# A change to a kernel

A Trainium2 kernel in Tile. Each change is traced through the code before it is run; then its result is given, and at the end why.

## The inputs

From the reference program:

~~~python
D_MODEL = 1024
BATCH = 1
SEQ = 1024
DEPTH = 1
DEC_BATCH = 1
DEC_SEQ = 64
PAST_LEN = 128
CHUNK = 64
HEAD_DIM = 64
N_HEADS_A = 8
N_HEADS_IDX = 4
IDX_DIM = 64
TOPK_MAX = 256
IDX_QBLK = CHUNK
IDX_SCALE = (IDX_DIM * N_HEADS_IDX) ** -0.5
N_HEADS_B = 8
BAND_CHUNKS = 8
REL_BACK = 128
REL_SIZE = REL_BACK + CHUNK
T5_BUCKETS = 32
T5_MAX_DIST = 128
D_FF = 2816
LN_EPS = 1e-5
NEG_INF = -1e30
WIDTH_A = N_HEADS_A * HEAD_DIM
WIDTH_B = N_HEADS_B * HEAD_DIM
IN_SIZES = (WIDTH_A, WIDTH_A, WIDTH_A, N_HEADS_IDX * IDX_DIM, IDX_DIM, N_HEADS_IDX,
            WIDTH_B, WIDTH_B, WIDTH_B, D_MODEL, D_MODEL)
N_IN = sum(IN_SIZES)
kernel_name = 'chunk_stream_dsa_band_hybrid'
_drawn_inputs = setup_inputs
def setup_inputs(seed: int = 0) -> dict:
    key = jax.random.key(seed)
    ks = jax.random.split(key, 24)
    f32 = jnp.float32
    beta = (8.0 * DEPTH) ** -0.25
    band = min(BAND_CHUNKS * CHUNK, PAST_LEN)
    def nrm(k, shape, scale):
        return jax.random.normal(k, shape, f32) * scale
    col_scale = jnp.concatenate([jnp.full((s,), beta if i in (2, 8) else 1.0, f32)
                                 for i, s in enumerate(IN_SIZES)])
    return {
        'x_prompt': nrm(ks[0], (BATCH, SEQ, D_MODEL), 1.0),
        'x_sample': nrm(ks[1], (DEC_BATCH, DEC_SEQ, D_MODEL), 1.0),
        'cache_k_a': nrm(ks[2], (DEPTH, DEC_BATCH, PAST_LEN, N_HEADS_A, HEAD_DIM), 1.0),
        'cache_v_a': nrm(ks[3], (DEPTH, DEC_BATCH, PAST_LEN, N_HEADS_A, HEAD_DIM), 1.0),
        'cache_kidx_a': nrm(ks[4], (DEPTH, DEC_BATCH, PAST_LEN, IDX_DIM), 1.0),
        'cache_k_b': nrm(ks[5], (DEPTH, DEC_BATCH, band, N_HEADS_B, HEAD_DIM), 1.0),
        'cache_v_b': nrm(ks[6], (DEPTH, DEC_BATCH, band, N_HEADS_B, HEAD_DIM), 1.0),
        't5_bias': nrm(ks[7], (N_HEADS_A, T5_BUCKETS), 0.5),
        'ln1_g': 1.0 + nrm(ks[8], (DEPTH, D_MODEL), 0.05),
        'ln1_b': nrm(ks[9], (DEPTH, D_MODEL), 0.02),
        'ffn1_wi': nrm(ks[10], (DEPTH, D_MODEL, 2 * D_FF), D_MODEL ** -0.5),
        'ffn1_wo': nrm(ks[11], (DEPTH, D_FF, D_MODEL), beta * D_FF ** -0.5),
        'ln2_g': 1.0 + nrm(ks[12], (DEPTH, D_MODEL), 0.05),
        'ln2_b': nrm(ks[13], (DEPTH, D_MODEL), 0.02),
        'w_in': nrm(ks[14], (DEPTH, D_MODEL, N_IN), D_MODEL ** -0.5) * col_scale,
        'rel_bias_b': nrm(ks[15], (DEPTH, N_HEADS_B, REL_SIZE), 0.5),
        'w_branch_a': nrm(ks[16], (DEPTH, WIDTH_A, D_MODEL), beta * WIDTH_A ** -0.5),
        'w_branch_b': nrm(ks[17], (DEPTH, WIDTH_B, D_MODEL), beta * WIDTH_B ** -0.5),
        'w_out': nrm(ks[18], (DEPTH, D_MODEL, D_MODEL), beta * D_MODEL ** -0.5),
        'ln3_g': 1.0 + nrm(ks[19], (DEPTH, D_MODEL), 0.05),
        'ln3_b': nrm(ks[20], (DEPTH, D_MODEL), 0.02),
        'ffn2_wi': nrm(ks[21], (DEPTH, D_MODEL, 2 * D_FF), D_MODEL ** -0.5),
        'ffn2_wo': nrm(ks[22], (DEPTH, D_FF, D_MODEL), beta * D_FF ** -0.5),
    }
def setup_inputs(seed=0):
    import zlib
    import numpy as np
    out = dict(_drawn_inputs(seed))
    spreads = {}
    factors = {'t5_bias': 4.072,
     'ln1_b': 2.735,
     'ln2_b': 2.719,
     'rel_bias_b': 6.227,
     'w_branch_b': 3.021,
     'ln3_b': 2.95}
    for name, (base, spread) in spreads.items():
        noise = np.random.default_rng([zlib.crc32(name.encode()), seed]).standard_normal(out[name].shape)
        drawn = base * np.exp(spread * noise) if base else spread * noise
        out[name] = jnp.asarray(drawn.astype(out[name].dtype))
    for name, factor in factors.items():
        out[name] = (out[name] * factor).astype(out[name].dtype)
    return out
~~~

## The kernel

This version passes the check below. Parts that the changes do not touch are left out, as marked.

~~~python
from contextlib import ExitStack
import numpy as np
import concourse.bass as bass
import concourse.tile as tile
from concourse import mybir
from concourse._compat import with_exitstack
import concourse._compat as _compat
def _quiet(msg, *args, **kwargs):
    pass
_compat.warn_once_per_call_stack = _quiet
_compat.log.warn_once_per_call_stack = _quiet
try:
    bass.log.warn_once_per_call_stack = _quiet
except Exception:
    pass
F32 = mybir.dt.float32
F32R = mybir.dt.float32r
BF = mybir.dt.bfloat16
F16 = mybir.dt.float16
I32 = mybir.dt.int32
U16 = mybir.dt.uint16
AF = mybir.ActivationFunctionType
OP = mybir.AluOpType
P = 128
D = 1024
KT = D // P
SEQ = 1024
DEC = 64
PAST = 128
NT = SEQ + DEC
NK = SEQ + PAST + DEC
TB = [384, 384, 320]
TO = [0, 384, 768]
DFF = 2816
NF = DFF // P
GROUPS = [3, 3, 4, 4, 4, 4]
RING = 5
HEADS = 8
TOPK = 256
TOPK_S = (PAST + DEC) // 4
ALPHA = float(2.0 ** 0.25)
EPS = 1e-5
GATES_B, GATES_A = [2,4,3,3],[0,0,0]
UNITS = (((0, 1), (2, 3)), ((4, 5), (6, 7)), ((8,),))
BANKS_S = 3
BANKS_T = 5 - BANKS_S
WH = 2.0
WP = 1.0
WD = 2.0
LEAD = 400.0
AGAIN = 4000.0
SLACK = 1500.0
EARLY = 3
NEG = -1e30
BIG = 3e38
def token_cols(b):
    if b < 2:
        return [(0, TO[b], TB[b])]
    return [(0, TO[2], SEQ - TO[2]), (SEQ - TO[2], SEQ + PAST, DEC)]
class Stream:
    def __init__(self, gen, rate):
        self.gen, self.rate, self.credit, self.done = gen, rate, 0.0, False
    def step(self):
        if not self.done:
            try:
                next(self.gen)
            except StopIteration:
                self.done = True
    def tick(self):
        self.credit += self.rate
        while self.credit >= 1.0 and not self.done:
            self.credit -= 1.0
            self.step()
    def finish(self):
        while not self.done:
            self.step()
def halves(x):
    return x.bitcast(U16).rearrange("p (n two) -> p n two", two=2)
def is_ap(x):
    return isinstance(x, bass.AP)
class Timed:
    def __init__(self, plan, name, real):
        self._plan, self._name, self._real = plan, name, real
    def __getattr__(self, op):
        real, plan, name = getattr(self._real, op), self._plan, self._name
        def call(*args, **kw):
            r = real(*args, **kw)
            aps = [x for x in args if is_ap(x)]
            outs, ins = aps[:1], aps[1:]
            for k, x in kw.items():
                if is_ap(x):
                    (outs if k in ("out", "accum_out") else ins).append(x)
            plan.count(name, op, outs, ins, args, kw)
            return r
        return call
class Plan:
    LAT = 130.0
    def __init__(self, nc):
        self.t = dict(pe=0.0, act=0.0, dve=0.0, pool=0.0, sync=0.0)
        self.wr, self.rd, self.queues, self.last = {}, {}, {e: {} for e in ("act", "dve", "pool", "pe", "any")}, 0.0
        self.dma, self.table = 0.0, 0
        self.tensor, self.scalar = Timed(self, "pe", nc.tensor), Timed(self, "act", nc.scalar)
        self.vector, self.gpsimd = Timed(self, "dve", nc.vector), Timed(self, "pool", nc.gpsimd)
        self.sync = Timed(self, "sync", nc.sync)
    TABLES = {AF.Exp: 1, AF.Silu: 2, AF.Sqrt: 3, AF.Sigmoid: 4}
    def cost(self, e, op, outs, ins, args, kw):
        n = outs[0].free_size()
        if e == "pe":
            if op == "transpose":
                return max(27, 0.833 * n)
            return (max(256, n) if ins[0].dtype == F32R else max(384, 4 * n)) / 2.4 + 2.5
        psum = any(x.space == bass.MemoryType.PSUM for x in ins)
        if e == "act":
            t = self.TABLES.get(args[2])
            load = t is not None and t != self.table
            self.table = t or self.table
            extra = (is_ap(kw.get("bias")) or is_ap(kw.get("scale"))) + ("accum_out" in kw)
            return (51 if psum else 93) + 0.833 * n + 93 * extra + 1283 * load
        if e == "dve":
            if op == "memset":
                return 8 + n
# ... lines 122 to 128 stand in the diff
    @staticmethod
    def region(x):
        step, size = x.ap[0][0], mybir.dt.size(x.dtype)
        if x.space == bass.MemoryType.DRAM or not step:
            return 0, 1 << 40, 0, 1 << 40
        p, lo = divmod(x.offset, step)
        return p, p + x.ap[0][1], lo * size, (lo + 1 + sum((n - 1) * st for st, n in list(x.ap)[1:])) * size
    def after(self, e, aps, writes=False):
        t = 0.0
        for x in aps:
            k = x.tensor.name
            for d in (self.wr, self.rd) if writes else (self.wr,):
                if k in d:
                    p0, p1, lo, hi = self.region(x)
                    for (q0, q1, l, h), end, by in d[k]:
                        if p0 < q1 and q0 < p1 and lo < h and l < hi:
                            t = max(t, end + (0.0 if by == e and (e == "pe" or writes) else self.LAT))
        return t
    @staticmethod
    def note(d, k, r, end, e, same):
        old = d.get(k, ())
        d[k] = [x for x in old if not (r[0] <= x[0][0] and x[0][1] <= r[1] and r[2] <= x[0][2] and x[0][3] <= r[3]
                                       and (same is None or x[2] == same) and x[1] <= end)] + [(r, end, e)]
    def count(self, e, op, outs, ins, args, kw):
        dma = op == "dma_start"
        start = max(self.t[e], self.after(e, ins), self.after(e, outs, True))
        if dma:
            self.t[e] = start + (1038 if e == "pool" else 60)
            self.dma = max(self.dma, start + 1400) + 4 * outs[0].size() / 360.0
            e, end = "dma", self.dma + 300
        else:
            end = self.t[e] = start + self.cost(e, op, outs, ins, args, kw)
            self.last = end
        for x in ins:
            self.note(self.rd, x.tensor.name, self.region(x), end, e, e)
        for x in outs:
            self.note(self.wr, x.tensor.name, self.region(x), end, e, None)
    def follow(self, new, old):
        x = [(end, e) for d in (self.wr, self.rd) for _, end, e in d.get(old, ())]
        if x:
            self.rd[new] = [((0, 1 << 40, 0, 1 << 40),) + max(x)]
    def done_with(self, name):
        return max((x[1] for d in (self.wr, self.rd) for x in d.get(name, ())), default=0.0) + self.LAT
    def task(self, e, queue, fn, deps=(), prio=5, gate=None, reads=(), at=0.0, when=None, slack=0.0):
        t = Task()
        t.some = e if isinstance(e, tuple) else ()
        e = "any" if t.some else e
        t.e, t.fn, t.deps, t.prio, t.gate, t.reads, t.at, t.when, t.end = e, fn, list(deps), prio, gate, reads, at, when, None
        t.slack = slack
        self.queues[e].setdefault(queue, []).append(t)
        return t
    def chain(self, name, gen, prio=9):
        def go(prev):
            x = next(gen, None)
            if x is None:
                return
            if isinstance(x, list):
                prev = [self.task(e, name, fn, prev, prio) for e, fn in x]
                x = next(gen)
            e, at = x if isinstance(x, tuple) else (x, 0.0)
            t = self.task(e, name, None, prev, prio, None, (), at)
            t.fn = lambda: go([t])
        go([])
    def start(self, t):
        if any(d.end is None for d in t.deps) or (t.gate is not None and not t.gate()):
            return None
        reads = t.reads() if callable(t.reads) else t.reads
        r = max([t.at, t.when() if t.when else 0.0, self.after("any" if t.some else t.e, reads)] + [d.end + self.LAT for d in t.deps])
        if t.some:
            t.e = min(t.some, key=lambda x: max(r, self.t[x[0]]) + x[1])[0]
        return max(r + LEAD, self.t["pe"]) if t.e == "pe" else max(r, self.t[t.e])
    def advance(self, idle=False):
        some = False
        while True:
            best, now = None, self.t["pe"]
            for e, qs in self.queues.items():
                for name, q in qs.items():
                    if not q:
                        continue
                    s = self.start(q[0])
                    if s is None or (s > now and not idle):
                        continue
                    key = (s + q[0].slack, q[0].prio)
                    if best is None or key < best[0]:
                        best = (key, s, q)
# ... lines 214 to 249 left out
def tile_trunk(ctx, tc, a):
# ... lines 251 to 298 left out
    def free_slot():
        free = [t for t in slots if t not in holder or holder[t] in finished]
        return min(free, key=lambda t: holder.get(t, -1)) if free else None
# ... lines 302 to 352 left out
    def add(ap, fn, cols=1024, pool=False, blocks=(0, 1, 2)):
# ... lines 354 to 362 left out
    def add_joint(items, before=None, after=None, cols=1024, pool=False, drop=()):
# ... lines 364 to 410 left out
    def layer_norm(b, Y, ACC, gi, tmp, put, room=None):
# ... lines 412 to 465 left out
        def root():
            r = z["r"] = tmp.tile([P, 4], F32, name="rstd", tag="rstd", bufs=3)
            for m, c in parts:
                nc.scalar.activation(r[:m, c], z["v"][:m, c], AF.Sqrt, bias=epst[:m])
# ... lines 470 to 481 left out
        def scale(k):
# ... lines 483 to 488 left out
        for k in range(KT):
            if room is None:
                t1 = plan.task("dve", f"ln_n{b}", lambda k=k: scale(k), [t_bc], 3)
# ... lines 492 to 496 left out
    def last_norm(d, b, Y, ACC, tmp, room, put):
# ... lines 498 to 525 left out
        def squares(k):
# ... lines 527 to 531 left out
            if EARLY < k < KT - 1:
                z["tr"] = plan.task(shared(n), "z_r", lambda e: rest(k, e),
                                    [z["t", k - 1], z["t", k]] + ([z["tr"]] if k > EARLY + 1 else []), 3, None, [Y[k, b]])
# ... lines 535 to 568 left out
        def root():
            nc.scalar.activation(z["q"][:m, :4], z["q"][:m, :4], AF.Sqrt, bias=epst[:m])
# ... lines 571 to 580 left out
        t_d = plan.task("pe", "z", begin, [z["tr"]], 1, two)
# ... lines 582 to 599 left out
    def put_split(X, alloc, keep=None):
        def put(k, b, y, bias, t0):
            n = TB[b]
            def plus_bias(e, out):
                if e == "act":
                    nc.scalar.activation(out, y[:, :n], AF.Identity, bias=bias)
                else:
                    nc.vector.tensor_scalar(out, y[:, :n], bias, None, op0=OP.add)
# ... lines 608 to 618 left out
            def lo(e):
                x = X[k, b]
                if keep is None:
                    nc.vector.scalar_tensor_tensor(x[:, 1, :n], y[:, :n], bias, x[:, 0, :n].bitcast(F32),
# ... lines 623 to 817 left out
    def start():
        roles.update(mm=[0, 1, 2, 3, 4], ln=[5, 6, 7])
        zero, p = G1.tmp.tile([P, 512], BF, name="zero", tag="silu", bufs=5), bank("ln")
# ... lines 821 to 850 left out
    Z, A = Bag(), Bag()
# ... lines 852 to 906 left out
    def index_scores():
        zp, KIW, KH, QI, WI = Z.zp, Z.KIW, Z.KH, Z.QI, Z.WI
        for t0 in range(0, 9, 4):
# ... lines 910 to 913 left out
            for t in range(t0, min(9, t0 + 4)):
                m = P if t < 8 else DEC
                nc.scalar.activation(WI[:m, t, :], p[:m, (t - t0) * P + 64:(t - t0) * P + 68], AF.Copy,
                                     scale=1.0 / 16.0)
        Z.rl, Z.ix, Z.at, Z.have = 0, 0, 0, set()
        Z.sc = Z.left.tile([P, 2, SEQ], F32, name="sc")
        for i in (8, 2, 3, 4, 5, 6, 7):
            scores_of(i)
    def scores_of(i):
        zp, KH, QI, WI = Z.zp, Z.KH, Z.QI, Z.WI
        m, n, base = shape_of(i)
        box = Bag()
        for c0 in range(0, n, 512):
            for h in range(4):
                def piece(c0=c0, h=h, b=Bag()):
                    cn = min(512, n - c0)
                    def qk():
                        Z.ix += 1
                        b.p = bank("ix")
                        kk, qc = slice(base + c0, base + c0 + cn), slice(i * P, i * P + m)
                        for y in range(2):
                            nc.tensor.matmul(b.p[:m, :cn], QI[h][:, qc], KH[:, y, kk], start=y == 0, stop=y == 1)
                    def relu():
                        Z.ix -= 1
                        Z.rl += 1
                        b.r = Z.left.tile([P, 512], F32, name="rl", tag="rl", bufs=2)
                        nc.scalar.activation(b.r[:m, :cn], b.p[:m, :cn], AF.Relu)
                    def add_in():
                        Z.rl -= 1
                        if c0 == 0 and h == 0:
                            box.sc = Z.sc[:, Z.at % 2]
                            Z.at += 1
                        sc = box.sc
                        if h == 0:
                            nc.vector.tensor_scalar(sc[:m, c0:c0 + cn], b.r[:m, :cn], WI[:m, i, h:h + 1], 0.0,
                                                    op0=OP.mult, op1=OP.add)
                        else:
                            nc.vector.scalar_tensor_tensor(sc[:m, c0:c0 + cn], b.r[:m, :cn], WI[:m, i, h:h + 1],
                                                           sc[:m, c0:c0 + cn], op0=OP.mult, op1=OP.add)
                        if h == 3 and c0 + cn == n:
                            if i < 8:
                                nc.vector.memset(sc[:64, n - 64:n], NEG)
                            nc.gpsimd.dma_start(sc_d[:m, i * SEQ:i * SEQ + n], sc[:m, :n])
                            Z.have.add(i)
                            for c in list(TOPKS):
                                if Z.have.issuperset(TOPKS[c][0]):
                                    plan.chain("topk" + c, topk(c, TOPKS.pop(c)), 6.0)
                    t1 = plan.task("pe", "iqk", qk, [Z.cached], 5, lambda: Z.ix < 5, [QI[h], KH],
                                   when=bank_of("ix"))
                    t2 = plan.task("act", "irelu", relu, [t1], 5, lambda: Z.rl < 2)
                    plan.task("dve", "iadd", add_in, [t2], 5, None, [WI])
                piece()
    TOPKS = dict(a=((7, 8), (6,)), b=((4, 3), (5, 2)))
    def begin_scores():
        assert holder["i1"] in finished
        close("keep1")
        mk = pool(open_("mk"), "mk")
        A.mk = {i: mk.tile([P, shape_of(i)[1]], BF, name=f"mk{i}") for i in (8, 2, 3, 4, 5, 6, 7)}
        Z.left = pool(open_("idx2"), "idx2")
        A.sc = A.sel.tile([P, 2, SEQ + PAST + DEC], F32, name="scores", tag="w_i1")
        A.junk = A.sel.tile([P, SEQ], BF, name="junk")
        roles.update(mm=[0, 1, 2], ix=[3, 4, 5, 6, 7])
        index_scores()
    jobs.append(begin_scores)
    add_gates(2 - 1)
    jobs.append(lambda: slots.pop("i0"))
    add_gates(1)
    def to_attention():
        finish_streams()
        plan.until(lambda: not plan.busy("iqk", "irelu", "iadd"))
        assert holder["i0"] in finished
        close("idx")
        close("idx2")
        roles.update(mm=[0, 1], s=[2, 3, 4][:BANKS_S], t=[4, 5, 6][BANKS_S - 2:], o=[7])
        Z.zp = ap_ = A.p = pool(open_("att"), "att")
        A.tp = pool(open_("band"), "band")
        A.far = A.tp.tile([P, 448], BF, name="far")
        nc.gpsimd.memset(A.far, 0.0)
        nc.gpsimd.memset(A.far[64:, :64], NEG)
    jobs.append(to_attention)
    def topk(c, batches):
        for batch in batches:
# ... lines 996 to 1002 stand in the diff
            all_ = A.sc[:, "ab".index(c)]
# ... lines 1004 to 1028 stand in the diff
                m, n, _ = shape_of(i)
# ... lines 1030 to 1037 stand in the diff
            for j, i, m, n, x, mask in sc:
                k = TOPK if i < 8 else TOPK_S
                nc.vector.tensor_scalar(mask, x, 0.0, 0.0, op0=OP.is_ge, op1=OP.add, accum_out=cnt[:m, j:j + 1])
                nc.vector.tensor_scalar(sg[:, j:j + 1], cnt[:, j:j + 1], float(k), 2.0, op0=OP.is_ge, op1=OP.mult)
                yield "dve"
            nc.vector.tensor_scalar(sg, sg, -1.0, None, op0=OP.add)
            nc.vector.tensor_tensor(kp, sg, cc, op=OP.mult)
            nc.vector.tensor_tensor(kp, kp, dd, op=OP.add)
            def magnitude(j, m, x):
                nc.vector.tensor_scalar(x, x, sg[:m, j:j + 1], 0.0, op0=OP.mult, op1=OP.max)
            for j, i, m, n, x, mask in sc:
                magnitude(j, m, x)
                yield "dve"
                nc.vector.tensor_copy(mask.bitcast(U16), halves(x)[:, :, 1])
                yield "dve"
# ... lines 1053 to 1062 stand in the diff
                key = mask.bitcast(U16)
                magnitude(j, m, x)
                yield "dve"
                nc.vector.scalar_tensor_tensor(key, key, Th[:m, j:j + 1], halves(x)[:, :, 0],
                                               op0=OP.is_equal, op1=OP.mult)
                yield "dve"
            yield from search(16)
            load()
            yield "dve"
            nc.vector.tensor_scalar(ih, Th, 65536.0, None, op0=OP.mult)
            nc.vector.tensor_copy(il, t)
            nc.vector.tensor_tensor(ih, ih, il, op=OP.bitwise_or)
            nc.vector.tensor_tensor(T, ih.bitcast(F32), sg, op=OP.mult)
            yield "dve", plan.t["pe"] + AGAIN
            for j, i, m, n, x, mask in sc:
                k = TOPK if i < 8 else TOPK_S
                yield "dve"
                nc.vector.tensor_scalar(mask, x, T[:m, j:j + 1], 0.0, op0=OP.is_gt, op1=OP.add,
                                        accum_out=cnt[:m, j:j + 1])
                yield "dve"
                nc.vector.tensor_scalar(cnt[:, j:j + 1], cnt[:, j:j + 1], -1.0, float(k), op0=OP.mult, op1=OP.add)
                yield "dve"
                nc.vector.tensor_scalar(x, x, T[:m, j:j + 1], None, op0=OP.is_equal)
                yield "dve"
                cum = A.junk.bitcast(F16)[:m, :n]
                nc.vector.tensor_tensor_scan(cum, x, x, 0.0, op0=OP.add, op1=OP.max)
                nc.vector.scalar_tensor_tensor(x, cum, cnt[:m, j:j + 1], x, op0=OP.is_le, op1=OP.mult)
                yield "dve"
                nc.vector.tensor_scalar(x, x, 1.0, -NEG, op0=OP.subtract, op1=OP.mult)
                yield "dve"
                nc.vector.scalar_tensor_tensor(mask, mask, -NEG, x, op0=OP.mult, op1=OP.add)
                yield "dve"
    pairs = {}
    def new_pair(br, p):
        def go():
            plan.until(lambda: len(A.open) < 2)
            ap_ = A.p
            t = Bag()
            t.k = ap_.tile([P, 2, NK], F32R, name="k2", tag="k2", bufs=2)
            t.q = ap_.tile([P, 2, NT], F32R, name="q2", tag="q2", bufs=2)
            t.ql = ap_.tile([P, NT], F32R, name="ql", tag="ql", bufs=2)
            t.v = ap_.tile([P, 10, 256], F32R, name="v2", tag="v2", bufs=2)
            t.bt = ap_.tile([P, 2, 256], F32, name="bt", tag="bt", bufs=2)
            z, users = new_z()
            kc = z[:, :2 * PAST].rearrange("p (x c) -> p x c", x=2)
            nc.sync.dma_start(t.bt.rearrange("p h c -> p (h c)"), bt_d[br][:, p * 512:(p + 1) * 512])
            nc.sync.dma_start(kc[:, 0], a["ckT"][br * 512 + p * P:br * 512 + (p + 1) * P])
            nc.sync.dma_start(kc[:, 1], a["cv"][br * P:(br + 1) * P, p * P:(p + 1) * P])
            t.vs, t.ready = [], []
            put_k(t, [(0, SEQ, PAST)], kc[:, 0], users)
            hi, lo = put_v(t, 8, P, kc[:, 1:2, :])
            t1 = plan.task("act", "vhi", hi, (), 3, None, [z])
            t2 = plan.task("dve", "vlo", lo, [t1], 3)
            t.vs += [t1, t2]
            users += [t1, t2]
            pairs[br, p] = t
        return go
    HALF = [(slice(h * 64, h * 64 + 64), slice(64 - h * 64, 128 - h * 64)) for h in range(2)]
    zs = []
    def new_z():
        if len(zs) > 1:
            plan.until(lambda: all(t.end is not None for t in zs[-2]))
        zs.append([])
        return A.p.tile([P, 384], F32, name="z", tag="z", bufs=2), zs[-1]
    def put_k(t, cols, z, users):
        n = sum(m for _, _, m in cols)
        for h, (mine, other) in enumerate(HALF):
            def hi(e, mine=mine, h=h):
                for c, k, m in cols:
                    if e == "act":
                        nc.scalar.activation(t.k[mine, h, k:k + m], z[mine, c:c + m], AF.Copy)
                    else:
                        nc.vector.tensor_copy(t.k[mine, h, k:k + m], z[mine, c:c + m])
            def lo(e, mine=mine, other=other, h=h):
                for c, k, m in cols:
                    of(e).tensor_tensor(t.k[other, h, k:k + m], z[mine, c:c + m],
                                        t.k[mine, h, k:k + m].bitcast(F32), op=OP.subtract)
            t1 = plan.task((("act", 93 + 0.84 * n), ("dve", WD * (69 + 0.52 * n))), "khi", hi, (), 3, None, [z])
            t2 = plan.task(adders(n), "klo", lo, [t1], 3)
            t.ready += [t1, t2]
# ... lines 1143 to 1166 left out
    def f_q(br, p):
        def fn(b, w):
# ... lines 1169 to 1175 left out
            nc.scalar.activation(raw, ps[:, :n], AF.Copy, scale=0.125)
# ... lines 1177 to 1227 left out
    def add_unit(br, p, h, tiles_):
# ... lines 1229 to 1233 left out
        def scores(i):
# ... lines 1235 to 1251 left out
            def piece(x, c0, c1):
# ... lines 1253 to 1262 left out
                def largest():
                    for s0, s1 in ((c0, min(c1, near)), (max(c0, near), c1)):
# ... lines 1265 to 1274 left out
                        nc.vector.tensor_tensor_reduce(box.w[:m, s0 - lo:s1 - lo], b.ps[:m, s0 - c0:s1 - c0], plus,
                                                       -1.0, BIG if box.mx is None else box.mx[:m], OP.add, OP.min,
                                                       accum_out=nm[:m])
# ... lines 1278 to 1284 left out
            def exp():
                box.sm = ap_.tile([P, 1], F32, name="sm", tag="sm", bufs=12)
                nc.scalar.activation(box.w[:m, :n], box.w[:m, :n], AF.Exp, bias=box.mx[:m], scale=-1.0,
                                     accum_out=box.sm[:m])
            def inv():
                nc.vector.reciprocal(box.sm[:m], box.sm[:m])
            def norm():
                nc.scalar.activation(box.w[:m, :n], box.w[:m, :n], AF.Copy, scale=box.sm[:m])
# ... lines 1293 to 1301 left out
        order = sorted(ks, key=lambda kt: (-len(ks[kt]), kt))
# ... lines 1303 to 1403 left out
    def to_dsa():
# ... lines 1405 to 1409 left out
        A.dgb = A.tp.tile([P, 256], BF, name="dgb")
# ... lines 1411 to 1428 left out
    add(last_gate, f_last_gate, pool=True)
# ... lines 1430 to 1478 left out
    def fetch(order, tag, bufs, load):
        order, ready = list(order), {}
        def ask(key):
            while key not in ready or (order and len(ready) < bufs):
# ... lines 1483 to 1485 left out
            return ready.pop(key)
# ... lines 1487 to 1564 left out
    def put_out(k, b, y, bias, t0):
        n = TB[b]
        def out(e):
            g = lnp[:, 4, k:k + 1]
            if e == "act":
                nc.scalar.activation(y[:, :n], y[:, :n], AF.Identity, bias=lnp[:, 5, k:k + 1], scale=g)
# ... lines 1571 to 1601 left out
def _layout(i):
# ... lines 1603 to 1614 left out
    off = {"qa": 0, "ka": 512, "va": 1024, "qi": 1536, "ki": 1792, "wi": 1856, "qb": 1860, "kb": 2372,
           "vb": 2884, "ga": 3396, "gb": 4420}
    col = lambda n, k: w[:, off[n]:off[n] + k]
    z = np.concatenate([col("ki", 68), np.zeros((1024, 60), np.float32), col("qi", 256),
                        col("ka", 512), col("qa", 512), col("kb", 512), col("qb", 512),
# ... lines 1620 to 1637 left out
def kernel(**inputs):
# ... lines 1639 to 1656 left out
    ka, kb, ki = g["o_ka"].T, g["o_kb"].T, g["o_ki"].T
    va, vb = g["o_va"].T, g["o_vb"].T
    return (c(y[:SEQ])[None], c(y[SEQ:])[None],
            heads(ka[:SEQ], 8), heads(va[:SEQ], 8), c(ki[:SEQ])[None, None],
            heads(kb[512:SEQ], 8), heads(vb[512:SEQ], 8),
            heads(ka[SEQ:], 8), heads(va[SEQ:], 8), c(ki[SEQ:])[None, None],
            heads(np.concatenate([g["o_ckb"], kb[SEQ:]]), 8), heads(np.concatenate([g["o_cvb"], vb[SEQ:]]), 8))
~~~

## The check

Each version is built for the chip and then run in the instruction-level simulator with its race detector on. The run must end, and the outputs must be finite and agree with the reference within bounds. A version can fail by a data race, a semaphore race, a deadlock, NaN or inf, wrong values, a read of memory that it has not written, or a refusal by the build. The simulator fills memory that was never written with NaN and refuses most reads of bytes that still belong to an earlier tile. Tile gives a tile its slot at its first write; tiles of one tag take their slots in the order in which the code first writes them, while other ready work may be reordered; a deadlock over slots is found when the kernel is built.

## Change 1, to the kernel above

~~~diff
--- before.py
+++ after.py
@@ -122,7 +122,7 @@
             if op in ("tensor_scalar", "tensor_copy") and "accum_out" not in kw and not psum:
                 return 69 + 0.52 * n + 61 * any(is_ap(x) and x.free_size() == 1 for x in args[2:])
             if op == "tensor_scalar" and args[1].dtype == U16:
-                return 130 + 0.52 * n
+                return 131 + 1.042 * n
             scalar = any(is_ap(x) and x.free_size() == 1 for x in args[1:])
             return 69 + 1.042 * n + 61 * (scalar and op != "reciprocal")
         return 30 + 0.85 * n if op == "memset" else 146 + 2.106 * n
@@ -996,7 +996,7 @@
             nb = len(batch)
             small = lambda name, dt=F32: A.sel.tile([P, 2], dt, name=name + c, tag=name + c)[:, :nb]
             cnt, kp, sg, cc, dd, T = (small(x) for x in ("cnt", "kp", "sg", "cc", "dd", "T"))
-            t, tr, kb = (small(x) for x in ("t", "tr", "kb"))
+            t, tr, kb, nn = (small(x) for x in ("t", "tr", "kb", "nn"))
             tm, Th = cc, dd
             ih, il = small("ih", I32), small("il", I32)
             sc, at = [], 0
@@ -1004,25 +1004,31 @@
             def load():
                 for j, i, m, n, x, _ in sc:
                     nc.sync.dma_start(x, sc_d[:m, i * SEQ:i * SEQ + n])
-            def reach(j, m, n, key, x):
-                nc.vector.tensor_scalar(x.bitcast(BF)[:, :n], key, tr[:m, j:j + 1], 0.0, op0=OP.is_ge, op1=OP.add,
-                                        accum_out=cnt[:m, j:j + 1])
+            def below(j, m, n, key, x):
+                if by_act(j):
+                    nc.scalar.activation(x.bitcast(BF)[:, :n], key, AF.Sign, bias=tr[:m, j:j + 1], scale=-1.0,
+                                         accum_out=cnt[:m, j:j + 1])
+                else:
+                    nc.vector.tensor_scalar(x.bitcast(BF)[:, :n], key, tr[:m, j:j + 1], 0.0, op0=OP.is_lt, op1=OP.add,
+                                            accum_out=cnt[:m, j:j + 1])
+            def by_act(j):
+                return j == 0
             def counts():
-                return [("dve", lambda a=(j, m, n, mask.bitcast(U16), x): reach(*a)) for j, i, m, n, x, mask in sc]
+                return [("act" if by_act(j) else "dve", lambda a=(j, m, n, mask.bitcast(U16), x): below(*a))
+                        for j, i, m, n, x, mask in sc]
             def search(bits):
-                nc.vector.memset(t, 0.0)
-                nc.vector.memset(tr, float(1 << (bits - 1)))
+                nc.vector.memset(tr, float(1 << (bits - 1)) - 0.5)
                 for bit in range(bits - 1, -1, -1):
                     yield counts()
                     if bit:
                         nc.vector.tensor_scalar(tm, tr, float(-(1 << (bit - 1))), None, op0=OP.add)
                     yield "dve"
-                    nc.vector.tensor_tensor(kb, cnt, kp, op=OP.is_ge)
+                    nc.vector.tensor_tensor(kb, cnt, kp, op=OP.is_le)
                     yield "dve"
                     if bit:
                         nc.vector.scalar_tensor_tensor(tr, kb, float(1 << bit), tm, op0=OP.mult, op1=OP.add)
                     else:
-                        nc.vector.tensor_scalar(kb, kb, -1.0, None, op0=OP.add)
+                        nc.vector.tensor_scalar(kb, kb, -0.5, None, op0=OP.add)
                         yield "dve"
                         nc.vector.tensor_tensor(t, tr, kb, op=OP.add)
             for j, i in enumerate(batch):
@@ -1030,8 +1036,9 @@
                 x, at = all_[:m, at:at + n], at + n
                 sc.append((j, i, m, n, x, A.mk[i][:m]))
                 k, half = TOPK if i < 8 else TOPK_S, (n + 1) / 2
-                nc.gpsimd.memset(cc[:, j:j + 1], k - half)
-                nc.gpsimd.memset(dd[:, j:j + 1], half)
+                nc.gpsimd.memset(cc[:, j:j + 1], (half - k) * (2.0 if by_act(j) else 1.0))
+                nc.gpsimd.memset(dd[:, j:j + 1], n - half * (2.0 if by_act(j) else 1.0))
+                nc.gpsimd.memset(nn[:, j:j + 1], float(n))
             load()
             nc.gpsimd.memset(cnt, 0.0)
             yield "dve", plan.t["pe"] + 5000
@@ -1053,10 +1060,11 @@
             yield from search(15)
             yield "dve"
             nc.vector.tensor_copy(Th, t)
-            nc.vector.tensor_scalar(tr, t, 1.0, None, op0=OP.add)
+            nc.vector.tensor_scalar(tr, t, 0.5, None, op0=OP.add)
             yield counts()
             yield "dve"
             nc.vector.tensor_tensor(kp, kp, cnt, op=OP.subtract)
+            nc.vector.tensor_tensor(kp, kp, nn, op=OP.add)
             load()
             yield "dve", plan.t["pe"] + AGAIN
             for j, i, m, n, x, mask in sc:
~~~

### Trace

1. The hunks, in order.
- Hunk 1: the cost estimate for a U16 `tensor_scalar` with an accumulator output. It affects planning only.
- Hunk 2: a new small tile `nn`, [P, 2] F32, tag `"nn" + c`, in `A.sel`.
- Hunk 3: `reach` becomes `below`. For j = 0 it is a ScalarE `Sign` activation on the U16 key, with `bias=tr`, `scale=-1.0` and `accum_out=cnt`. For j = 1 it is a VectorE `is_lt` count. The memset of `t` goes, `tr` starts at 2^(bits-1) − 0.5, the compare becomes `is_le`, and the last offset becomes −0.5.
- Hunk 4: new values for `cc` and `dd`, and a memset of `nn`.
- Hunk 5: `tr = t + 0.5`, and `kp` gains `+ nn` after the subtraction of `cnt`.

2. Shapes. `shape_of` is left out. From `memset(sc[:64, n - 64:n], NEG)` and `all_` of 1216 columns, the batch (7, 8) has n = 1024 and n = 192, which sum to 1216. The batches are (7, 8), (6,), (4, 3), (5, 2). So j = 0 is tile 7, 6, 4 or 5, with n = 1024, 896, 640 or 768, m = 128 and k = 256. Tile 8, with m = 64 and k = 48, always has j = 1 and stays on VectorE.

3. What does `kp` mean in the old code? `kp = sg*cc + dd`, with `cc = k - half`, `dd = half` and half = (n+1)/2. For sg = +1, kp = k. For sg = −1, kp = n + 1 − k. Call this rank K. The old bit test is count(key ≥ T) ≥ K for an integer trial T.

4. New `kp` on the VectorE column (j = 1). `cc = half - k` and `dd = n - half`. For sg = +1, kp = n − k. For sg = −1, kp = n − 2·half + k = k − 1, which is n − (n + 1 − k). So kp = n − K in both cases. With tr = T − 0.5 and integer keys, `is_lt` counts L = count(key < T) = n − G, where G = count(key ≥ T). The test L ≤ n − K is G ≥ K. For tile 8, n = 192 and half = 96.5 give cc = 48.5 and dd = 95.5, so kp = 144 or 47, as expected. The first search on this column equals the old one.

5. New `kp` on the ScalarE column (j = 0). The activation computes Sign(−key + tr). The argument is a half-integer below 65536, so it is exact in fp32 and never zero. The sum is S = L − G = n − 2G. The test G ≥ K becomes S ≤ n − 2K. Here `cc = 2(half - k)` = n + 1 − 2k and `dd = n - 2*half` = −1. For sg = +1, kp = n − 2k. For sg = −1, kp = 2k − n − 2, and n − 2(n + 1 − k) gives the same. For tile 7, cc = 513 and kp = 512 or −514. This column agrees as well.

6. The search by hand, bits = 15. `tr` starts at 16383.5, so T = 16384. At bit 14, tm = tr − 8192 and the new tr = kb·16384 + tm, which is 24575.5 or 8191.5. These are the old trials less 0.5. At bit 7 the step is −64 and +128·kb, and the −0.5 offset is carried along. At bit 0, t = tr + kb − 0.5 = T − 1 + kb, the old formula. For bits = 16 the start is 32767.5 and the largest tr is 65534.5, still exact.

7. Is `t` read unwritten now that its memset is gone? Its first access is the write `tensor_tensor(t, tr, kb, op=OP.add)` over all 128 rows, and `tensor_copy(Th, t)` follows it. Rows 64 to 127 of `cnt` for tile 8 come from `memset(cnt, 0.0)`, and `cc`, `dd` and `nn` are set on all rows. Every source of `t` is therefore finite and written.

8. The rank for the second search. The old code counted G' = count(key ≥ Th + 1) and set kp = K − G' = K2.
- The second keys are the low halves where `key == Th`, and 0 elsewhere. Every trial has T ≥ 1, so the zeros always count as below.
- New code: tr = Th + 0.5 is T = Th + 1 less 0.5.
- VectorE column: kp − cnt + nn = (n − K) − (n − G') + n = n − K2, the form step 4 needs.
- ScalarE column: (n − 2K) − (n − 2G') + n = n − 2·K2, the form step 5 needs.
- Example for tile 7 with K = 256 and G' = 250: 512 − 524 + 1024 = 1012 = 1024 − 12.

9. `cc` and `dd` double as `tm` and `Th`. They are read into `kp` before `search` first writes `tm`, and `Th` is written after the first search. `nn` has its own tile and is not overwritten before hunk 5 reads it. In a later batch the `nn` tag is allocated again. Its GpSimd memset waits for the earlier tile's last VectorE read, which is already issued and depends on nothing in the new batch, so no slot cycle forms.

10. Ordering of the new ScalarE work. It reads `mask` and `tr`, both written by VectorE, and it writes `x.bitcast(BF)[:, :n]` and `cnt[:m, 0:1]`. In `chain`, a yielded list becomes tasks that depend on `prev`, and the next generator segment depends on those tasks. The program order is therefore: count, then `tm`, then the compare, then the new `tr`. Tile derives the semaphores from these reads, writes and overwrites. The junk write covers the first 2n bytes of the column's own `x`, which `load()` refills afterwards. The two engines write different columns of `cnt`, in SBUF. No PSUM bank is involved.

11. Can the planner stall? The queue `"topk" + c` now exists under both `act` and `dve`, and each holds tasks in creation order. The dependencies point only at earlier tasks. `cost` reads `args[2]`, which is `AF.Sign`, passed by position, and `TABLES.get` returns None for it, which the code handles. The changed cost in hunk 1 affects planning only.

12. Operand legality. The bias is a [128, 1] fp32 SBUF pointer, the scale is an immediate, and the output is BF16 holding ±1 exactly. The Trainium skill, ScalarE: Activation LUTs, lists sign among the 1-ULP functions and states that an activation computes func(scale·in + bias) in fp32 and can give an accumulator output. The passing `exp` uses the same combination of bias, scale and `accum_out` into fp32. For a uint16 input to an activation, the Trainium skill does not say. This point stays open and is the remaining risk. A value-converted U16 is what steps 5 and 8 assume.

13. Does the ScalarE accumulator replace `cnt` or add to it? The `exp` call writes `accum_out=box.sm` into a freshly allocated tile with no memset and yields finite sums, so the output replaces the old contents. Each count therefore starts clean. `nn` adds a few padded bytes per chain, too small to need a space sum.

14. Weighing. The arithmetic on both columns reproduces the old thresholds exactly, every new read has a writer, and Tile orders the cross-engine accesses. The riskiest new access is the ScalarE read of `tr` with its write to `cnt[:m, j:j + 1]`. It is closed by `yield counts()` followed by `yield "dve"` ahead of `tensor_tensor(kb, cnt, kp, op=OP.is_le)`. The only open possibility is a refusal of the U16 input on ScalarE at build time. The forecast is that the version passes.

Verdict before the run: it passes the check (chance of passing: 82 in 100).

### Result

The version produced NaN or inf.

~~~text
NonfiniteError: iha_7648 has 64 nan elements, 25%
~~~

## Trying a fix

`iha_7648` is chain a's `ih`, [P, 2]; 64 of its 256 elements are the 25%: likely rows 64 to 127 of column 1, which tile 8 (m = 64) never counts. There `cnt` stays 0, so `sg` is -1. Formerly `kp` was 145, `is_ge` failed on every bit and `t` became 0. Now `kp` is 48.5 * -1 + 95.5 = 47, and `is_le` holds on every bit: `t` reaches 32767. After `nn`, `kp` is 239 and the second search reaches 65535. The joined word is 0x7FFFFFFF, a NaN when `ih.bitcast(F32)` is read. The turned compare set it off. The idle rows need a count that always fails it. The memset of `cnt` supplies that in both searches; other printed columns count all 128 rows.

~~~diff
--- before.py
+++ after.py
@@ -1041,5 +1041,5 @@
                 nc.gpsimd.memset(nn[:, j:j + 1], float(n))
             load()
-            nc.gpsimd.memset(cnt, 0.0)
+            nc.gpsimd.memset(cnt, float(SEQ))
             yield "dve", plan.t["pe"] + 5000
             for j, i, m, n, x, mask in sc:
~~~

With 1024 in the idle rows, `sg` is +1 and `kp` is 144, then 144 - 1024 + 192 = -688. Both compares fail on every bit, so `t`, `ih` and `T` end at 0. Counted rows are overwritten by `accum_out`, whose repeated use without clearing implies replacement. No tile or space is added. The remaining risk is a wrong value from the U16 `Sign` count, which the NaN could have hidden. Chance of passing: 88 in 100.

The patched version passed the check.

The run confirms that no NaN remains and that the outputs agree; it was not run on a chip. The patch cures the fault: the idle rows now end at 0, with no added order and nothing of the change given up. Only rows that no count writes keep the new fill, so the pass bears out the rows that the try called likely. The live rows compute what they did before the patch. The m = 64 and n = 192 of tile 8, and the try's "other printed columns count all 128 rows", rest on `shape_of`, which is left out; the printed `m = P if t < 8 else DEC` agrees with the row counts. Taking the full-tile steps to `T` on `[:m]` per column would be another place to mend; that was not run.

## Why change 1 failed

The deciding rule comes from the message and the code together: the simulator refuses a nonfinite operand that a VectorE instruction such as this `tensor_tensor` reads as a float, even in rows whose result no later step reads. As an integer tile `ih` holds no NaN; it has one only where `ih.bitcast(F32)` reads it. By the code only the checker objects, because `T` is read solely as `T[:m, j:j + 1]` (not run on a chip).

The trace in hindsight. Step 7 reached the right rows and stopped early: "Rows 64 to 127 of `cnt` for tile 8 come from `memset(cnt, 0.0)`" and "Every source of `t` is therefore finite and written." That is true, but it assumed that a finite `t` is harmless and never computed its value. Step 4 already held kp = 47 for sg = −1. No step visited the printed lines from `tensor_scalar(ih, Th, 65536.0, ...)` to `ih.bitcast(F32)`, which cover all 128 rows.

Step 14's "reproduces the old thresholds exactly" is false for those 64 rows. So is step 4's "The first search on this column equals the old one", and step 14's "only open possibility" left out this fault.

Step 10's order is also off, without harm: in `chain`, `x = next(gen)` runs the segment after `yield counts()` at once, so `tm` is issued before the count tasks run, and only the segment after `yield "dve"` waits on them.

The sums of steps 4, 5, 6 and 8 recount correctly for live rows. The U16 input on ScalarE, left open in step 12, was not refused; the patched version keeps it, which settles nothing about the chip.

To carry over. When a change alters a compare or its threshold, run the fill value of the rows that `[:m]` writes skip through the new compare by hand. Follow the result to any later full-tile step that could make or read a nonfinite value, such as a bitcast from integer to float.
